# A change to a kernel

A Trainium2 kernel in Tile. Each change is traced through the code before it is run; then its result is given, and at the end why.

## The reference

~~~python
import numpy as np
def setup_inputs():
    batch, seq_len, in_dim, out_dim = 16, 2048, 256, 256
    rank = 16
    return {
        "x": np.random.randn(batch, seq_len, in_dim).astype(np.float32),
        "W": np.random.randn(in_dim, out_dim).astype(np.float32) * 0.02,
        "lora_A": np.random.randn(in_dim, rank).astype(np.float32) * 0.02,
        "lora_B": np.random.randn(rank, out_dim).astype(np.float32) * 0.02,
        "lora_E": np.random.randn(rank).astype(np.float32),
        "scale": np.float32(1.0),
    }
def reference(x: np.ndarray, W: np.ndarray, lora_A: np.ndarray, lora_B: np.ndarray,
              lora_E: np.ndarray, scale: float) -> np.ndarray:
    batch, seq_len, in_dim = x.shape
    out_dim = W.shape[1]
    x_flat = x.reshape(-1, in_dim)
    y = x_flat @ W
    lora_out = x_flat @ lora_A
    lora_out = lora_out * lora_E
    lora_out = lora_out @ lora_B
    y = y + scale * lora_out
    return y.reshape(batch, seq_len, out_dim).astype(np.float32)
import numpy as _np_drawn
_drawn = setup_inputs
def setup_inputs():
    _np_drawn.random.seed(8457646)
    return _drawn()
~~~

## The kernel

This version passes the check below.

~~~python
import concourse.bass as bass
import concourse.tile as tile
from concourse import mybir
PLAN = [48, 32, 48, 32, 48, 48]
PIECES = {0: [16, 32], 2: [24, 24]}
SLOTS = [48, 48, 48, 32]
LEAD = 4
AFTER = {1: [4, 5]}
HOLD = 14, 1
ISSUE_LOAD, ISSUE_STORE = {5: 17}, {}
S, G = 8, 4
P = 128
FP32 = mybir.dt.float32
BF16 = mybir.dt.bfloat16
class Count:
    def __init__(self, nc, name):
        self.sem = nc.alloc_semaphore(name)
        self.total = 0
    def by(self, ins, n=1):
        self.total += n
        ins.then_inc(self.sem, n)
        return self.total
def kernel_body(tc, x, W, lora_A, lora_B, lora_E, scale, out):
    nc = tc.nc
    x_flat = x.flatten_outer_dims()
    out_flat = out.flatten_outer_dims()
    N, K = x_flat.shape
    M = out_flat.shape[1]
    R = lora_B.shape[0]
    KC = K // P
    assert K == M and sum(PLAN) * P == N
    starts = [sum(PLAN[:i]) * P for i in range(len(PLAN))]
    steps = [(i, r) for i, b in enumerate(PLAN) for r in range(0, b, S)]
    NS = len(steps)
    assert NS % 2 == 0
    def rows_of(flat, i):
        b, r0 = PLAN[i], starts[i]
        return flat[r0:r0 + b * P, :].rearrange("(p b) k -> p b k", b=b)
    def sbuf(name, shape, dt):
        return nc.alloc_sbuf_tensor(name, shape, dt).ap()
    def psum(name, shape, dt):
        return nc.alloc_psum_tensor(name, shape, dt).ap()
    slots = [sbuf(f"xy{s}", [P, rows, K], FP32) for s, rows in enumerate(SLOTS)]
    a_sb = sbuf("a_sb", [P, KC, R], FP32)
    e_sb = sbuf("e_sb", [R, 1], FP32)
    w_sb = sbuf("w_sb", [P, KC, M], FP32)
    b_sb = sbuf("b_sb", [R, M], FP32)
    b_bf = sbuf("b_bf", [R, M], BF16)
    ate = sbuf("ate", [R, KC, P], BF16)
    weff = sbuf("weff", [P, KC, M], BF16)
    ident = sbuf("ident", [P, P], FP32)
    xb = [sbuf(f"xb{k}", [P, S, K], BF16) for k in range(2)]
    words = [t[:, :, :].rearrange("p s k -> p (s k)").bitcast(FP32).rearrange("p (s w) -> p s w", s=S) for t in xb]
    xt = [sbuf(f"xt{k}", [P, S, P], FP32) for k in range(2)]
    pairs = [t[:, :, :].rearrange("p s t -> p (s t)").bitcast(BF16).rearrange("p (s t c) -> p s t c", s=S, c=KC) for t in xt]
    ps_xt = [psum(f"psum_xt{k}", [P, S, P], FP32) for k in range(2)]
    ps_y = [psum(f"psum_y{k}", [P, G, M], FP32) for k in range(2)]
    ps_at = ps_xt[1][:R, :KC, :]
    ps_aeb = ps_xt[1][:, S // 2:, :].rearrange("p s t -> p (s t)").rearrange("p (c m) -> p c m", c=KC)
    s_w, s_a, s_b, s_e = (Count(nc, f"s_{k}") for k in "wabe")
    pieces = {}
    for i, b in enumerate(PLAN):
        parts = PIECES.get(i, [b])
        pieces[i] = [(sum(parts[:j]), n) for j, n in enumerate(parts)]
    s_ld = {(i, r): Count(nc, f"s_ld{i}_{r}") for i in pieces for r, n in pieces[i]}
    s_st = [Count(nc, f"s_st{i}") for i in range(len(PLAN))]
    s_id, s_set, s_v, s_t, s_m, s_y = (
        Count(nc, k) for k in ("s_id", "s_set", "s_v", "s_t", "s_m", "s_y"))
    can_m = nc.alloc_semaphore("can_m")
    can_t = [nc.alloc_semaphore(f"can_t{k}") for k in range(2)]
    can_y = [[nc.alloc_semaphore(f"can_y{h}_{k}") for k in range(2)] for h in range(S // G)]
    def slot(i):
        return slots[i % LEAD][:, :PLAN[i], :]
    opening = []
    def transfer(queue, count, **aps):
        ins = queue.dma_start(**aps)
        for names in opening:
            names.add(ins.ins.name)
        count.by(ins, 16)
    def load(i):
        for r, n in pieces[i]:
            transfer(nc.sync, s_ld[i, r], out=slot(i)[:, r:r + n, :], in_=rows_of(x_flat, i)[:, r:r + n, :])
    def store(i):
        transfer(nc.sync, s_st[i], out=rows_of(out_flat, i), in_=slot(i))
    def spent(engine, count):
        engine.wait_ge(count.sem, count.total).then_inc(count.sem, -count.total)
    def take(sem):
        nc.tensor.wait_ge(sem, 1).then_inc(sem, -1)
    opening.append(tc.info.no_tile_sem_insts)
    transfer(nc.sync, s_w, out=w_sb, in_=W.rearrange("(p c) m -> p c m", c=KC))
    transfer(nc.scalar, s_a, out=a_sb, in_=lora_A.rearrange("(p c) r -> p c r", c=KC))
    transfer(nc.scalar, s_b, out=b_sb, in_=lora_B)
    transfer(nc.scalar, s_e, out=e_sb, in_=lora_E[:, None])
    for i in range(LEAD):
        load(i)
    opening.clear()
    tc.close()
    tc.compile()
    s_id.by(nc.gpsimd.memset(ident, 0.0))
    nc.gpsimd.wait_ge(s_id.sem, 1)
    s_id.by(nc.gpsimd.affine_select(
        out=ident, in_=ident, compare_op=mybir.AluOpType.not_equal, fill=1.0, base=0,
        pattern=[[-1, P]], channel_multiplier=1))
    def rounded(t):
        i, r = steps[t]
        if (i, r) in s_ld:
            nc.vector.wait_ge(s_ld[i, r].sem, 16)
        if t == HOLD[0]:
            for _ in range(10):
                nc.vector.engine_nop()
            nc.vector.wait_ge(s_st[HOLD[1]].sem, 16)
        nc.vector.tensor_copy(out=xb[t % 2], in_=slot(i)[:, r:r + S, :]).then_inc(can_t[t % 2], 1)
    def copied(t):
        nc.vector.wait_ge(s_t.sem, t + 1)
        nc.vector.tensor_copy(out=xt[t % 2], in_=ps_xt[t % 2]).then_inc(can_m, 1)
    nc.vector.wait_ge(s_b.sem, 16)
    s_v.by(nc.vector.tensor_copy(out=b_bf, in_=b_sb))
    nc.tensor.wait_ge(s_a.sem, 16)
    nc.tensor.wait_ge(s_id.sem, 2)
    for c in range(KC):
        at_done = nc.tensor.transpose(ps_at[:, c, :], a_sb[:, c, :], ident)
    s_set.by(at_done)
    nc.vector.wait_ge(s_e.sem, 16)
    nc.vector.wait_ge(s_set.sem, 1)
    s_v.by(nc.vector.tensor_scalar(
        out=ate, in0=ps_at, scalar1=e_sb, scalar2=float(scale),
        op0=mybir.AluOpType.mult, op1=mybir.AluOpType.mult))
    nc.tensor.wait_ge(s_v.sem, 2)
    for c in range(KC):
        aeb_done = nc.tensor.matmul(ps_aeb[:, c, :], ate[:, c, :], b_bf, start=True, stop=True)
    s_set.by(aeb_done)
    nc.vector.wait_ge(s_w.sem, 16)
    nc.vector.wait_ge(s_set.sem, 2)
    s_v.by(nc.vector.tensor_add(out=weff, in0=w_sb, in1=ps_aeb))
    rounded(0)
    rounded(1)
    for t in range(NS):
        copied(t)
        if t + 2 < NS:
            rounded(t + 2)
    nc.vector.sem_inc(can_t[NS % 2], 1)
    def transposed(k):
        nc.tensor.wait_ge(can_t[k], 1)
        for j in range(S):
            done = nc.tensor.transpose(ps_xt[k][:, j, :], words[k][:, j, :], ident)
            if j == 1:
                done.then_inc(can_t[k], -1)
        done.then_inc(s_t.sem, 1)
    def multiplied(k):
        take(can_m)
        for h in range(S // G):
            nc.tensor.wait_ge(can_y[h][k], 1)
            for j in range(G):
                for c in range(KC):
                    done = nc.tensor.matmul(
                        ps_y[h][:, j, :], pairs[k][:, h * G + j, :, c], weff[:, c, :],
                        start=(c == 0), stop=(c == KC - 1))
                if j == 0:
                    done.then_inc(can_y[h][k], -1)
            done.then_inc(s_m.sem, 1)
    transposed(0)
    nc.tensor.wait_ge(s_v.sem, 3)
    with nc.tensor.Fori(0, NS // 2):
        for k in range(2):
            transposed(1 - k)
            multiplied(k)
    s_t.total, s_m.total = NS + 1, NS * S // G
    for h in range(S // G):
        nc.scalar.sem_inc(can_y[h][0], 1)
    n = 0
    for i, r in [(i, r + g) for i, r in steps for g in range(0, S, G)]:
        n += 1
        nc.scalar.wait_ge(s_m.sem, n)
        t, h = divmod(n - 1, S // G)
        y = nc.scalar.copy(out=slot(i)[:, r:r + G, :], in_=ps_y[h])
        free = can_y[h][(t + 1) % 2]
        if r + G < PLAN[i]:
            y.then_inc(free, 1)
        else:
            done = s_y.by(y)
            if n < s_m.total:
                nc.scalar.wait_ge(s_y.sem, done)
                nc.scalar.sem_inc(free, 1)
            nc.sync.wait_ge(s_y.sem, done)
            if i in ISSUE_STORE:
                nc.sync.wait_ge(s_t.sem, ISSUE_STORE[i])
            store(i)
            for later in AFTER.get(i, []):
                nc.sync.wait_ge(s_st[later - LEAD].sem, 16)
                if later in ISSUE_LOAD:
                    nc.sync.wait_ge(s_t.sem, ISSUE_LOAD[later])
                load(later)
    for count in [s_a, s_id]:
        spent(nc.tensor, count)
    spent(nc.tensor, s_v)
    for count in [s_b, s_e, s_w, s_set, s_t] + list(s_ld.values()):
        spent(nc.vector, count)
    spent(nc.scalar, s_m)
    nc.tensor.wait_ge(can_y[0][NS % 2], 1).then_inc(can_y[0][NS % 2], -1)
    for count in [s_y] + s_st:
        spent(nc.sync, count)
_INS = ['x', 'W', 'lora_A', 'lora_B', 'lora_E', 'scale']
_OUTS = [((16, 2048, 256), 'float32')]
_NUMBERS = {'scale': 1.0}
def kernel(**inputs):
    import numpy as _np
    import concourse.bacc as _bacc
    import concourse.tile as _tile
    from concourse import mybir as _mybir
    from concourse.bass_utils import run_bass_kernel_spmd as _run
    nc = _bacc.Bacc("TRN2", target_bir_lowering=False, num_devices=1)
    arrays, args = {}, []
    for name in _INS:
        if name in _NUMBERS:
            args.append(_NUMBERS[name])
            continue
        a = _np.ascontiguousarray(inputs[name])
        if a.dtype.kind in "iu":
            a = a.astype(_np.int64)
        arrays[f"in_{name}_dram"] = a
        args.append(nc.dram_tensor(f"in_{name}_dram", a.shape, _mybir.dt.from_np(a.dtype), kind="ExternalInput").ap())
    for i, (shape, dtype) in enumerate(_OUTS):
        dt = _mybir.dt.from_np(_np.dtype(dtype))
        args.append(nc.dram_tensor(f"out_{i}_dram", shape, dt, kind="ExternalOutput").ap())
    with _tile.TileContext(nc) as tc:
        kernel_body(tc, *args)
    r = _run(nc, [arrays], core_ids=[0])
    got = tuple(r.results[0][f"out_{i}_dram"] for i in range(len(_OUTS)))
    return got[0]
~~~

## The check

Each version is built for the chip and then run in the instruction-level simulator with its race detector on. The run must end, and the outputs must be finite and agree with the reference within bounds. A version can fail by a data race, a semaphore race, a deadlock, NaN or inf, wrong values, a read of memory that it has not written, or a refusal by the build. The simulator fills memory that was never written with NaN and refuses most reads of bytes that still belong to an earlier tile. Tile gives a tile its slot at its first write; tiles of one tag take their slots in the order in which the code first writes them, while other ready work may be reordered; a deadlock over slots is found when the kernel is built. The race detector takes semaphore waits and drains, with what follows from them, as order. Queue order serves between TensorE's matmuls and transposes, except in the row-tile case below; on another engine it does not order a compute instruction's write after an earlier compute instruction's read, whatever the distance. It also counts as data races, when nothing orders them, two engines on one PSUM bank and 32-partition quadrant, reads included; two matmuls from different row tiles of one tiling mode into one bank and quadrant; and two Pool instructions in which different Q7 cores both read or both write the same 16 partitions, the cores being counted from each operand's start partition. A wait on an engine's compute instruction covers its earlier compute instructions. Most reads of SBUF or PSUM bytes last written under another tensor's name are refused, padding included.

## Change 1, to the kernel above

~~~diff
--- before.py
+++ after.py
@@ -7,7 +7,7 @@
 LEAD = 4
 AFTER = {1: [4, 5]}
 HOLD = 14, 1
-ISSUE_LOAD, ISSUE_STORE = {5: 17}, {}
+ISSUE_LOAD, ISSUE_STORE = {5: 17}, {3: 26}
 S, G = 8, 4
 P = 128
 FP32 = mybir.dt.float32
~~~

### Trace

1. The diff has one hunk. `ISSUE_STORE` goes from `{}` to `{3: 26}`. In the scalar loop, at the end of tile 3, the branch `if i in ISSUE_STORE` now emits `nc.sync.wait_ge(s_t.sem, 26)` between sync's wait on `s_y` and `store(3)`. It touches semaphore `s_t`, the sync queue, `slots[3]` and the out rows of tile 3. No buffer, bank or shape changes.

2. Step numbering. `PLAN` gives 6, 4, 6, 4, 6, 6 steps, so NS = 32. Tile 0 has t 0..5, tile 1 has 6..9, tile 2 has 10..15, tile 3 has 16..19, tile 4 has 20..25, tile 5 has 26..31. Each `transposed` ends in `done.then_inc(s_t.sem, 1)`. The call before the loop gives 1, and trip 0 gives 2 and 3. A middle trip, trip 12, transposes steps 25 and 26, giving 26 and 27. The last trip, 15, transposes step 31 (32) and then the extra `transposed(0)` (33). The constant `s_t.total = NS + 1` = 33 agrees. The new threshold 26 therefore means that step 25, the last of tile 4, has been transposed.

3. Does sync block something that step 25 needs? Sync order is: four loads, store 0, store 1, wait `s_st[0]`, load 4, wait `s_st[1]`, wait `s_t` >= 17, load 5, store 2, wait `s_y` for tile 3, wait `s_t` >= 26, store 3, store 4, store 5, and the final waits. Step 25 needs load 4, issued earlier. `HOLD` at t = 14 needs `s_st[1]`, also issued earlier. ScalarE waits only on `s_m` and its own `s_y`; it never waits on sync. So `s_t` reaches 26 with sync parked there, and steps 26..31 need only load 5, which is already issued. No deadlock comes from the wait being late.

4. Does delayed store 3 endanger data? `slot(3)` is `slots[3]`, and with LEAD = 4 only tiles 4 and 5 are reloaded, into `slots[0]` and `slots[1]`. Nothing rewrites `slots[3]`. The store still follows sync's `wait_ge(s_y.sem, done)`, which covers ScalarE's writes. Final `spent(nc.sync, count)` for `s_st` covers completion. Data is clean.

5. Who lowers `s_t`? `spent(nc.vector, s_t)` emits a VectorE wait for 33 with an increment of -33. Every other wait on `s_t` has to be ordered before that. VectorE's own waits in `copied` precede it on its queue. Sync's wait for 17 precedes load 5, whose completion VectorE awaits at t = 26 through `s_ld[5, 0]`, so that older wait is closed.

6. Is the new wait for 26 ordered before the -33? What follows it on sync is store 3, store 4 and store 5, raising `s_st[3]`, `s_st[4]` and `s_st[5]`. Their readers are `spent(nc.sync, ...)`, on sync itself. `AFTER` is `{1: [4, 5]}`, which uses `s_st[0]` and `s_st[1]` only, and `HOLD` uses `s_st[1]`. VectorE's closing waits are `s_b`, `s_e`, `s_w`, `s_set`, `s_t` and the `s_ld` counts. The last load, load 5, stands before the new wait on sync, so its completion proves nothing about it.

7. Could an indirect path exist? The -33 needs `s_t` = 33. That needs TensorE's last `transposed(0)`, which needs `can_t[0]` from VectorE's final `sem_inc`, `can_m` from VectorE, and `can_y` from ScalarE. ScalarE's chain is `s_m` and `s_y`, with no sync signal. None passes through sync after load 5. If sync were slow leaving its `s_y` wait, VectorE could take `s_t` from 33 to 0, and sync would then wait for 26 for ever. In ordinary timing, sync sees 26 long before 33, so the program likely ends with right values, yet the order between clear and wait is absent.

8. Other semaphores: `s_y` is waited on by ScalarE and sync and cleared by sync after its later `s_y` waits, unchanged. `s_m`, `s_v` and `can_*` are untouched.

9. Weighing: data, space and progress are sound on the usual schedule. The one fault is that VectorE's `spent` of `s_t` is unordered with sync's new wait, which a detector working from waits would report as a semaphore race. A real hang requires a strongly delayed sync and ranks below. The forecast is a semaphore race.

Verdict before the run: it fails with a semaphore race (chance of passing: 6 in 100).

### Result

The version failed with a semaphore race.

~~~text
SemaphoreRace: DVE (I-467) decrements semaphore 121:s_t from 33 to 0 and is not ordered after SP (I-405)'s wait for it >= 26, which this update can make false again: on hardware the wait may pass before that, after it, or never.
~~~

## Trying a fix

Step 6 found this fault: DVE's I-467 is `spent(nc.vector, s_t)`, taking `s_t` from 33 to 0, and SP's I-405 is the new wait for 26 before `store(3)`. The clear has to follow both engines' waits; sync's closing loop is such a place.

~~~diff
--- before.py
+++ after.py
@@ -194,9 +194,9 @@
         spent(nc.tensor, count)
     spent(nc.tensor, s_v)
-    for count in [s_b, s_e, s_w, s_set, s_t] + list(s_ld.values()):
+    for count in [s_b, s_e, s_w, s_set] + list(s_ld.values()):
         spent(nc.vector, count)
     spent(nc.scalar, s_m)
     nc.tensor.wait_ge(can_y[0][NS % 2], 1).then_inc(can_y[0][NS % 2], -1)
-    for count in [s_y] + s_st:
+    for count in [s_y, s_t] + s_st:
         spent(nc.sync, count)
 _INS = ['x', 'W', 'lora_A', 'lora_B', 'lora_E', 'scale']
~~~

Sync's waits for 17 and 26 now precede the -33 on its own queue. The new risk is VectorE's waits in `copied`: the last, for 32, leads through `can_m`, the matmuls, `s_m` and ScalarE's last copy to sync's last `s_y` wait, so they come before it too. All 33 increments are awaited, and none needs sync's closing loop. A pass is likely. Chance of passing: 95 in 100.

The patched version passed the check.

The pass confirms that the semaphore race is gone with the clear on sync; the patched version was not run on a chip. It cures the fault: both changed lines are one move of the clear, and `ISSUE_STORE = {3: 26}` stays whole. Another place, not run, would be a VectorE wait on `s_st[3]` before its clear, with that semaphore's own clear moved along.

## Why change 1 failed

The rule, in the message, is that a decrement which can make a wait false again must be ordered after that wait. Before the change sync's only wait on `s_t` was the one before `load(5)`, and VectorE's wait for that load put its clear after it.

By the code a chip is exposed too: if sync reached the new wait only after the clear, it would wait for ever. That needs a very late sync; not run.

The trace in hindsight. The forecast was right. Step 6 decided it: what follows the new wait on sync raises only `s_st[3]` to `s_st[5]`, which only sync reads. Step 5 correctly named why the older wait for 17 was safe, and step 7 ruled out an indirect path through `can_t`, `can_m` or `can_y`. The recounts hold: 32 steps, `s_t` at 26 after step 25, 33 at the end. The result settles the missing order, and the pass of the patched version bears it out; neither shows the hang of step 7, which remains not run.

To carry over. When a change adds a wait on a semaphore that another engine later clears, check that something after that new wait reaches the clearing engine before its clear; an older wait's protection, here through load 5, does not extend to a wait issued after that load.
